# A change to a kernel

A Trainium2 kernel in raw Bass. Each change is traced through the code before it is run; then its result is given, and at the end why.

## The inputs

From the reference program:

~~~python
D_MODEL = 1024
BATCH = 1
SEQ = 128
DEPTH = 2
DEC_BATCH = 1
DEC_SEQ = 256
PAST_LEN = 128
GRID_W = 64
N_MOD = 6
EPS = 1e-6
POOL_WIDTH = 256
POOL_GROUPS = 4
POOL_GROUP_CH = POOL_WIDTH // POOL_GROUPS
POOL_WINDOWS = (2, 4, 8, 16)
SSD_WIDTH = 256
SSD_HEAD_DIM = 64
SSD_HEADS = SSD_WIDTH // SSD_HEAD_DIM
SSD_GROUPS = 2
SSD_STATE = 128
SSD_CONV = 5
SSD_CHUNK = 128
SSD_CONV_CH = SSD_WIDTH + 2 * SSD_GROUPS * SSD_STATE
ATT_HEADS = 4
ATT_HEAD_DIM = 64
ATT_QK = 2 * ATT_HEAD_DIM
ATT_V = 2 * ATT_HEAD_DIM
ATT_WIDTH = ATT_HEADS * ATT_V
Q_BLOCK = 128
ROPE_THETA = 10000.0
MIX_WIDTH = POOL_WIDTH + SSD_WIDTH + ATT_WIDTH
IN_COLS = POOL_WIDTH + SSD_WIDTH + SSD_CONV_CH + 2 * SSD_HEADS + 2 * ATT_HEADS * ATT_QK + ATT_HEADS * ATT_V
PEER_HEADS = 8
PEER_KEYS = 128
PEER_EXPERTS = PEER_KEYS * PEER_KEYS
PEER_TOPK = 16
PEER_QDIM = 256
PEER_HALF = PEER_QDIM // 2
PEER_BLOCK = 128
kernel_name = "hybrid_pool_ssd_diffattn_peer_dit_step"
~~~

The reference program's inputs, by name, type and shape:

~~~text
x_prompt: float32 [1, 128, 1024]
x_sample: float32 [1, 256, 1024]
cache_attn_k: float32 [1, 2, 128, 4, 128]
cache_attn_v: float32 [1, 2, 128, 4, 128]
state_ssd_fwd: float32 [1, 2, 4, 64, 128]
state_ssd_bwd: float32 [1, 2, 4, 64, 128]
c: float32 [1, 1024]
c_ctx: float32 [1024]
mod_w: float32 [2, 1024, 6144]
mod_b: float32 [2, 6144]
norm1_w: float32 [2, 1024]
norm2_w: float32 [2, 1024]
w_in: float32 [2, 1024, 2824]
pool_w: float32 [2, 4, 64, 64]
pool_scale: float32 [2, 256]
ssd_conv_w: float32 [2, 768, 5]
ssd_conv_b: float32 [2, 768]
ssd_A_log: float32 [2, 2, 4]
ssd_dt_bias: float32 [2, 2, 4]
ssd_D: float32 [2, 2, 4]
ssd_norm_w: float32 [2, 256]
attn_lambda: float32 [2, 4, 64]
attn_subln_w: float32 [2, 128]
w_out: float32 [2, 1024, 1024]
peer_wq: float32 [2, 1024, 2048]
peer_keys: float32 [2, 2, 8, 128, 128]
peer_u: float32 [2, 16384, 1024]
peer_v: float32 [2, 16384, 1024]
final_norm_w: float32 [1024]
~~~

## The kernel

This version passes the check below. Parts that the changes do not touch are left out, as marked.

~~~python
from contextlib import ExitStack
import numpy as np
import concourse.bass as bass
from concourse import mybir
ALU = mybir.AluOpType
ACT = mybir.ActivationFunctionType
F32 = mybir.dt.float32
U32 = mybir.dt.uint32
I32 = mybir.dt.int32
BF16 = mybir.dt.bfloat16
AX_X = mybir.AxisListType.X
P = 128
D = 1024
DB = D // P
DEPTH = 2
# ... lines 16 to 27 left out
CHUNK = 512
# ... lines 29 to 36 left out
SCORED_FROM, BEGUN_UNTIL = 80, 16
# ... lines 38 to 41 left out
DUOS = PICKS // DUO
VW_DUOS = 3
BESIDE_CHOOSING, BEHIND_CONTEXT = 25, 10
LENT_ROW, LEFT_ROWS = 8, 8
BESIDE_AHEAD = 2, 1, 2, 1, 2
UNDER_WAY = 8
CELLS = ((0, 1, 16), (1, 1, 8), (2, 2, 5), (4, 4, 3), (8, 8, 1))
PACKED = sum(rows * columns for _, rows, columns in CELLS)
NEG = -1e30
SHARED_STEP = 3
SHARED = 24
PER_CHUNK = CHUNK // P
FAR = 65536.0
BATCH = 8
RANK = 1024.0
LOWEST = -3.0e38
STEPS = 2 * DEPTH
RMS_SCALE = (0.375 * 0.5 ** (1 / 3)) ** 0.2
RMS_SEED = float(1594451496 - 2 ** 31)
RMS_CUBIC = (-10 / 3 * RMS_SCALE ** 2, 5 * RMS_SCALE ** 4)
RMS_LAST = 3 * 0.25 ** (1 / 3)
W_SLOTS = 2
W_PLACES = 5
BEHIND_PLACES = range(2 * DB * CHUNK // D, RING)
MOD_ROWS = 62
MOD_SUMS = {"first": [(0, j) for j in (2, 3, 0, 1)], "second": [(0, j) for j in (4, 5, 8, 9, 6, 7)],
            "next": [(1, j) for j in (2, 3, 0, 1, 4, 5, 8, 9, 6, 7, 10, 11)], "last": [(0, 10), (0, 11)]}
MOD_SUM_OF = {which: name for name, members in MOD_SUMS.items() for which in members}
MOD_SCALES = {"first": (0,), "second": (1,), "next": (0, 1), "last": ()}
MOD_AT = {"cum": [(0, 4), (0, 5)], "summed": [(0, 8), (0, 9)], "states": [(0, 6)], "scanned": [(0, 7), (1, 2)],
          ("head", 0): [(1, 3)], ("head", 1): [(1, 0)], ("head", 2): [(1, 1)], "mid": [(1, 4), (1, 5), (1, 8)],
          "keys": [(1, 9)], "turned": [(1, 6), (1, 7)]}
# ... lines 74 to 82 stand in the diff
MOD_LAST = [which for point in ("cum", "summed", "states") for which in MOD_BESIDE[point]]
PARTS = ((0, 4), (4, 8))
WIDEN_BEHIND = {1: (2, "mod_g1", 0), 2: (2, "mod_g1", 1), 3: (4, "mod_a", 0), 4: (4, "mod_a", 1), 5: (3, "mod_b", 0), 6: (3, "mod_b", 1)}
WQ_POINTS = (3, 7, 11, 13)
WQ_HALVES = (1, 5, 9)
SCORES_BEHIND = {True: {5: 0, 9: 1, 13: 2}, False: {}}
SCORES_FIRST = {5: 0, 7: 1}
W_IN = {"pz": (0, 512), "xb0": (512, 512), "xb1": (1024, 264), "q": (1288, 512), "k": (1800, 512), "v": (2312, 512)}
def shape_constants():
    j, i = np.arange(P)[:, None], np.arange(P)[None, :]
    parts = {
        "ident": (j == i).astype(np.float32),
        "tri": np.concatenate([(j <= i), (j >= i)], 1).astype(np.float32),
        "mask": np.concatenate([np.where(j <= i, 0.0, NEG), np.where(j >= i, 0.0, NEG)], 1),
        "ones": np.ones((P, 1)),
        "iota": np.tile(RANK * np.arange(TOPK, dtype=np.float32), (P, 1)),
        "quads": (j % QUAD == i % QUAD).astype(np.float32),
        "scales": np.stack([np.isin(j[:, 0] % QUAD // 2, ((2, 3), (8, 9))[i]) for i in range(2)], 1),
    }
    n = np.arange(2 * P)
    inv = 1.0 / (np.float32(10000.0) ** (np.arange(0, 32, 2, dtype=np.float32) / np.float32(32)))
    row = (n // GRID_W).astype(np.float32)[:, None] * inv.astype(np.float32)
    col = (n % GRID_W).astype(np.float32)[:, None] * inv.astype(np.float32)
    cos = np.concatenate([np.cos(row), np.cos(row), np.cos(col), np.cos(col)], 1)
    sin = np.concatenate([-np.sin(row), np.sin(row), -np.sin(col), np.sin(col)], 1)
    parts["cos"] = cos.reshape(2, P, 64).transpose(1, 0, 2).reshape(P, 128)
    parts["sin"] = sin.reshape(2, P, 64).transpose(1, 0, 2).reshape(P, 128)
    lam_init = [0.8 - 0.6 * float(np.exp(-0.3 * layer)) for layer in range(DEPTH)]
    parts["lam"] = np.tile(np.array([lam_init + [1.0 - x for x in lam_init]]), (P, 1))
    at, where = 0, {}
    for name, a in parts.items():
        where[name] = (at, a.shape[1])
# ... lines 115 to 141 left out
def build_pass(nc, io, where, known):
    jobs, events = known or ({}, {})
    stack = ExitStack()
    with stack:
        def sb(name, cols, dt=F32, rows=P):
            return stack.enter_context(nc.sbuf_tensor(name, [rows, cols], dt))
# ... lines 148 to 152 left out
        row_landed = [stack.enter_context(nc.semaphore(f"row_landed{n}")) for n in range(RING + W_SLOTS * DB * CHUNK // D + 42)]
        u_used = stack.enter_context(nc.semaphore("u_used"))
        v_used = stack.enter_context(nc.semaphore("v_used"))
        M = Marks(sems, events)
        mark, after = M.mark, M.after
        numbers = {}
        took = []
        x = [sb(f"x{t}", D) for t in range(3)]
        hn = [sb(f"hn{t}", D) for t in range(3)]
        mod_a, mod_b, mod_g1 = sb("mod_a", D), sb("mod_b", D), sb("mod_g1", D)
        mod_g2 = sb("mod_g2", D)
        wring = [sb(f"wring{n}", DB * CHUNK) for n in range(W_SLOTS)]
        ring = sb("ring", RING * D)
        rows = [ring[:, n * D:(n + 1) * D] for n in range(RING)]
        lent_line = sb("lent_line", 2 * D)
# ... lines 168 to 170 left out
        mod_norms = lent_line[:, D:2 * D]
# ... lines 172 to 183 left out
        h_kept = stack.enter_context(nc.psum_tensor("h_kept", [P, D], F32))
# ... lines 185 to 191 left out
        def region(at, n):
            return work[:, at:at + n]
# ... lines 194 to 197 left out
        def latent_layout(dense):
# ... lines 199 to 233 left out
            if dense:
                L.hT[1] = blocks_of(0, 8, 256)
                L.expert_acts = blocks_of(2048, SHARED, 256)
# ... lines 237 to 240 left out
                L.dense_sum = [region(8192 + t * D, D) for t in range(2)]
                L.junk = region(12824, D)
                L.products = [L.junk.bitcast(BF16)[:, j * D:(j + 1) * D] for j in range(2)]
                L.sel_t = [region(13848 + t * 384, 384) for t in range(2)]
                L.gated = [region(14616 + j * BATCH * SHARED, BATCH * SHARED) for j in range(2)]
# ... lines 246 to 278 left out
        layouts = [latent_layout(k == SHARED_STEP) if k % 2 else context_layout(k == 0) for k in range(STEPS)]
# ... lines 280 to 336 left out
        def full(*key):
            return sems["psum_full", number(key) % BANKS], number(key) // BANKS + 1
# ... lines 339 to 343 left out
        class Step:
            def __init__(self, k):
# ... lines 346 to 350 left out
                self.N = P * self.T
                self.NK = self.N + (P if self.lat else 0)
# ... lines 353 to 358 left out
        steps = [Step(k) for k in range(STEPS)]
        chunks = []
        for st in steps:
# ... lines 362 to 374 left out
            if st.dense:
                chunks += [((name, k, i), (used, k, 4 * i + 3)) for name, used in (("us", "ua"), ("vs", "vd"))
                           for i in range(SHARED // PER_CHUNK)]
# ... lines 378 to 384 left out
        for n in range(len(chunks)):
# ... lines 386 to 391 left out
            else:
                free = (2,) if chunks[n][0] == ("mod", *MOD_LATE[0]) else range(W_SLOTS)
# ... lines 394 to 398 left out
        def chunk_used(n):
            key = chunks[n][1]
            return after("mod_used", *key[1:]) if key[0] == "mod" else full(*key)
        def chunk_line(*key):
            return w_places[w_place[chunk_no[key]]][:, 0:DB * W_IN.get(key[0], (0, CHUNK))[1]]
        def chunk(*key):
            return chunk_line(*key).rearrange("p (b n) -> p b n", b=DB)
        def chunk_landed(*key):
            n = chunk_no[key]
            return w_landed[w_place[n]], 16 * w_filled[n]
        plans = gather_plans(steps)
        stream, after_step, ahead_from = [], {}, 0
        for k, plan in enumerate(plans):
            for name, events in plan.items():
                if name is None:
                    after_step[k] = len(stream)
                elif name == ("ahead", 0):
                    ahead_from = len(stream)
                for kind, ek, t, i in events:
                    if kind == "f":
                        stream.append((kind, ek, t, i))
                    elif kind in "uv":
                        stream += [(kind, ek, t, r) for r in range(i * UNIT, (i + 1) * UNIT)]
        first_v = next(key for key in stream if key[0] == "v")
        row_no = {key: n for n, key in enumerate(stream)}
        slots = [held[:, :] for held in rows]
        wide = {n: ring[:, n * D:(n + 2) * D] for n in range(0, RING, 2)}
        extra = []
        def spare(views, first, last):
            extra.append((range(len(slots), len(slots) + len(views)), first, last))
            slots.extend(views)
        def spare_line(line, n, first, last):
            for i in range(0, n - 1, 2):
                wide[len(slots) + i] = line[:, i * D:(i + 2) * D]
            spare([line[:, i * D:(i + 1) * D] for i in range(n)], first, last)
        left_from = ahead_from + LEFT_ROWS
# ... lines 435 to 446 stand in the diff
        extra.append((range(in_left + 2, in_left + 7), row_no["u", 2, 0, 0], begun))
        lent_by_step = {2: after_step[1], 3: begun}
        lent = len(slots)
        lent_from, turned_from, lent_until, turned_until = {}, {}, {}, {}
        for k in (1, 3):
            beside_rows = ("u", k - 1, 0), ("v", k - 1, 0)
            lent_from[k], lent_until[k] = row_no[*beside_rows[0], LENT_FROM], row_no[*beside_rows[1], LENT_UNTIL]
            turned_from[k], turned_until[k] = row_no[*beside_rows[0], TURNED_FROM], row_no[*beside_rows[1], TURNED_UNTIL]
        spare([hn[2][:, :], mod_g2[:, :]], lent_from[1], lent_until[1])
        spare([hn[0][:, :], hn[1][:, :]], turned_from[1], turned_until[1])
        extra.append((range(lent, lent + 2), lent_from[3], lent_until[3]))
        extra.append((range(lent + 2, lent + 4), turned_from[3], turned_until[3]))
        line_from = {k: row_no["f", k, 0, LENT_ROW] for k in (1, 3)}
        spare_line(lent_line, 2, line_from[1], row_no["u", 2, 0, 0])
        line = range(len(slots) - 2, len(slots))
        extra.append((line[1:], lent_from[3], row_no["f", 3, 0, 0]))
        extra.append((line, line_from[3], len(stream)))
        slot_of, held_before, filled, last_in, landings = [], {}, {}, {}, {}
        def last_held(i):
            return last_in.get(i, -2 if i in BEHIND_PLACES else -1)
        for n in range(len(stream)):
            free = list(range(RING)) + [i for which, first, last in extra if first <= n < last for i in which]
            if stream[n][0] == "f":
                slot = min((i for i in free if i in wide), key=lambda i: max(last_held(i), last_held(i + 1)))
                taken_now = (slot, slot + 1)
            else:
                slot = min(free, key=last_held)
                taken_now = (slot,)
            slot_of.append(slot)
            held_before[n] = sorted({last_in[i] for i in taken_now if i in last_in})
            for i in taken_now:
                last_in[i] = n
            landings[slot] = filled[n] = landings.get(slot, 0) + 1
        left_by = {after_step[STEPS - 3]: ("picked", STEPS - 3, 1),
                   left_from: ("picked", STEPS - 2, 0),
                   after_step[STEPS - 1]: ("picked", STEPS - 1, 1)}
# ... lines 483 to 498 left out
        def sums_of(k, t):
            return used_after["f" if steps[k].lat else "v", k, t, PICKS - 1]
        def norm_at(st, which):
            return 2 if st.early and which == 0 else 0
        def row(*key):
            n = row_no[key]
# ... lines 505 to 507 left out
        def _(sp):
            def load(dst, src, name, *key):
                sp.dma_start(dst, src).then_inc(*mark(name, *key, n=16))
            def load_chunk(*key):
                n = chunk_no[key]
                if w_before[n] is not None:
                    sp.wait_ge(*chunk_used(w_before[n]))
                kind = key[0]
                if kind == "mod":
                    src, at, width = io["mod_w"][key[1]], key[2] * CHUNK, CHUNK
                elif kind in ("us", "vs"):
                    src, at, width = io["peer_" + kind], key[2] * CHUNK, CHUNK
                elif kind in ("wo", "wq"):
                    src, at, width = io["w_out" if kind == "wo" else "peer_wq"][key[1] // 2], key[2] * CHUNK, CHUNK
                else:
                    src, (at, width) = io["w_in"][key[1] // 2], W_IN[kind]
                sp.dma_start(chunk_line(*key), src[:, DB * at:DB * (at + width)]).then_inc(w_landed[w_place[n]], 16)
# ... lines 525 to 530 left out
            def modulation(members):
                for which in members:
                    load_chunk("mod", *which)
# ... lines 534 to 540 left out
            for st in steps:
                k, layer = st.k, st.layer
                if st.first:
                    if k == 0:
                        modulation(MOD_SUMS["first"][2:])
                    load_chunk("q", k)
                    load_chunk("k", k)
                    if k == 0:
                        load_chunk("v", k)
# ... lines 550 to 555 left out
                elif not st.early:
                    load_chunk("q", k)
                    load_chunk("k", k)
                if k:
                    load_chunk("v", k)
                load_chunk("xb1", k)
                load_chunk("xb0", k)
# ... lines 563 to 566 left out
                load_chunk("pz", k)
                if st.lat:
                    sp.wait_ge(*after("picked", k - 1, steps[k - 1].T - 1))
                    sp.wait_ge(*after("states_out", layer))
                    sp.wait_ge(*after("h1", k, st.T - 1))
                    load(st.L.kT[:, :, st.N:st.NK], io["cached_k"][layer].rearrange("d (h n) -> d h n", h=ATT_HEADS),
                         "cache_in", layer)
                    load(st.L.v_cached, io["cache_attn_v"][0, layer].rearrange("n h d -> n (h d)"), "cache_in", layer)
                    load(st.L.enter0, io["states"][layer], "init_in", layer)
                    sp.wait_ge(*full("pz", k, st.T - 1))
                    load(st.L.band, io["band_lat"], "band_in", k)
                    if k == 1:
                        modulation(MOD_LAST)
                else:
                    sp.wait_ge(*taken("v", k, 0))
                    sp.dma_start(io["new_v"][0, layer].rearrange("n h d -> n (h d)"), st.L.v_nat[0])\
                      .then_inc(*mark("newv", layer, n=16))
                    if k == 0:
                        modulation(MOD_EARLY)
                load_chunk("wo", k, 0)
                load_chunk("wo", k, 1)
                if k == 0:
                    modulation(MOD_AT["mid"])
                    load_chunk("wq", k, 0)
                if not st.lat:
                    sp.wait_ge(*taken("st", k))
                    for d, name in enumerate(("new_f", "new_b")):
                        sp.dma_start(io[name][0, layer].rearrange("(g h) p n -> (h p) g n", g=2),
                                     st.L.enter0[:, d * 256:(d + 1) * 256].rearrange("p (g n) -> p g n", g=2))\
                          .then_inc(*mark("states_out", layer, n=16))
                sp.wait_ge(*full("o", k, st.T - 1, ATT_HEADS - 1))
                load(st.L.keysT, io["peer_keys"][layer], "keys_in", k)
                for cc in range(4):
                    if k or cc:
                        load_chunk("wq", k, cc)
                if st.dense:
                    for i in range(SHARED // PER_CHUNK):
                        load_chunk("us", k, i)
                if k == 0:
                    modulation(MOD_LATE[:1])
                    load_chunk("q", 1)
                    load_chunk("k", 1)
                    modulation(MOD_LATE[1:])
            for st in steps[-2:]:
                if st.lat:
                    sp.wait_ge(*after("h2", st.k, st.T - 1))
                else:
                    sp.wait_ge(*after("act_done", st.k, 0, PICKS // LOT - 1))
                    sp.wait_ge(v_used, used_by("v", lent_until[st.k + 1]))
                final_w = mod_a if st.lat else hn[st.X]
                load(final_w[:, :], io["final_norm_w"].rearrange("(a n) -> a n", a=1).broadcast_to([P, D]), "fw_in", st.k)
                if st.dense:
                    sp.wait_ge(*after("picked", st.k, st.T - 1))
                    load(st.L.count, io["count"], "count_in")
                    for i in range(SHARED // PER_CHUNK):
                        load_chunk("vs", st.k, i)
                for t in range(st.T):
                    sp.wait_ge(*after("y_ready", st.k, t))
                    dst = io["y_sample"][0, t * P:(t + 1) * P, :] if st.lat else io["y_prompt"][0]
                    sp.dma_start(dst, x[st.X + t][:, :]).then_inc(*mark("y_out", st.k, t, n=16))
            sp.wait_ge(*after("y_out", STEPS - 1, steps[-1].T - 1))
            sp.wait_ge(*after("newk", DEPTH - 1))
            sp.wait_ge(*after("newv", DEPTH - 1))
            sp.wait_ge(*after("states_out", DEPTH - 1))
        @block.gpsimd
        def _(pool):
            for n, (kind, k, t, r) in enumerate(stream):
                col = (steps[k].X + t) * PICKS
                if kind == "u" and r == 0:
                    pool.wait_ge(*after("indexed", k, t, 0))
                if kind == "u" and k == 0 and r == PARTS[1][0] * TOPK:
                    pool.wait_ge(*after("indexed", k, t, 1))
                if kind == "v" and r == 0:
                    pool.wait_ge(*after("picked", k, t))
                if kind == "f" and r == 0:
                    pool.wait_ge(*after("both_indexed", k, t))
                if not held_before[n] and slot_of[n] in (0, 4):
                    pool.wait_ge(*chunk_used(w_last[3 + slot_of[n] // 4]))
                if n in left_by:
# ... lines 646 to 651 stand in the diff
                    pool.wait_ge(*full("sel", SHARED_STEP, 1))
                if n == lent_from[1]:
                    pool.wait_ge(*after("h_kept", 0, 0))
                if n == turned_from[1]:
                    pool.wait_ge(*full("hT1", 1, 1, 1))
                for k_line in (1, 3):
                    if n == line_from[k_line]:
                        pool.wait_ge(v_used, sums_of(k_line - 1, 0))
                        pool.wait_ge(*after("mod_whole", "next"))
                if n == lent_from[3]:
                    pool.wait_ge(*after("mod_whole", "next"))
                    pool.wait_ge(*after("x_new", 1, 1))
                    pool.wait_ge(*after("h_kept", 2, 0))
                if n == turned_from[3]:
                    pool.wait_ge(*full("hT1", 3, 1, 1))
                for before in (stream[m] for m in held_before[n]):
                    pool.wait_ge(u_used if before[0] == "u" else v_used, used_after[before])
                if n in landed_first:
                    pool.wait_ge(*row(*stream[landed_first[n]])[1:])
                at = idx if kind == "u" else vidx
                nc.gpsimd.indirect_dma_start(
                    row(kind, k, t, r)[0], None, io["peer_both" if kind == "f" else "peer_one"],
                    bass.IndirectOffsetOnAxis(ap=at[:, col + r:col + r + 1], axis=0),
                    bounds_check=DEPTH * EXPERTS - 1 if steps[k].dense else None, oob_is_err=not steps[k].dense)\
                    .then_inc(row_landed[slot_of[n]], 16)
        @block.tensor
        def _(pe):
            mm, tr = nc.tensor.matmul, nc.tensor.transpose
            def modulation(members):
                for layer, j in members:
                    whole = MOD_SUMS[MOD_SUM_OF[layer, j]]
                    pe.wait_ge(*chunk_landed("mod", layer, j))
                    w = chunk("mod", layer, j)
# ... lines 685 to 763 left out
            def conv_project(st, blocks, key):
                pe.wait_ge(*chunk_landed(*key))
                w = chunk(*key)
                for i, bb in enumerate(blocks):
# ... lines 768 to 770 left out
                    for b in range(DB):
                        ins = mm(p[:, 0:st.N], w[:, b, i * P:(i + 1) * P], st.L.hT[0][:, b, 0:st.N],
# ... lines 773 to 809 left out
            def dense(st):
                k, T, N = st.k, st.T, st.N
# ... lines 812 to 846 left out
                for pair in range(2):
                    p = job(pe, "pl", k, pair)
                    for r in range(2):
                        g = 2 * pair + r
                        for ti in range(T):
                            ins = mm(p[64 * r:64 * r + 64, 0:N], st.L.pz[ti][:, g * 64:(g + 1) * 64],
                                     st.L.band[:, (g * T + ti) * N:(g * T + ti + 1) * N], start=(ti == 0), stop=(ti == T - 1))
                    ins.then_inc(*made("pl", k, pair))
                for pair in range(2):
                    p = job(pe, "pm", k, pair)
                    pe.wait_ge(*taken("pl", k, pair))
                    for r in range(2):
                        ins = mm(p[64 * r:64 * r + 64, 0:N], pool_w[64 * r:64 * r + 64, pair, :],
                                 st.L.pooledT[64 * r:64 * r + 64, pair, 0:N], start=True, stop=True)
# ... lines 861 to 993 left out
                def key_scores(t, i):
                    p = job(pe, "ps", k, t, i)
# ... lines 996 to 1000 left out
                    ins.then_inc(*made("ps", k, t, i))
                for b in range(16):
# ... lines 1003 to 1005 left out
                    for kb in range(DB):
                        ins = mm(p[:, 0:N], chunk("wq", k, b // 4)[:, kb, (b % 4) * P:(b % 4 + 1) * P], st.L.hT[1][:, kb, 0:N],
# ... lines 1008 to 1024 left out
                for t in range(T):
                    yield ("ps", t)
                    for name, _ in choosing(st, t):
                        yield name
                    yield ("exp", t)
# ... lines 1030 to 1039 left out
            def gather(kind, k, t, i):
# ... lines 1041 to 1045 left out
                if kind == "a":
                    p = job(pe, "ua", k, i)
                    if i % PER_CHUNK == 0:
                        pe.wait_ge(*chunk_landed("us", k, i // PER_CHUNK))
                    w, st = chunk("us", k, i // PER_CHUNK), steps[k]
                    for b in range(DB):
                        ins = mm(p[:, 0:st.N], w[:, b, i % PER_CHUNK * P:(i % PER_CHUNK + 1) * P], st.L.hT[1][:, b, 0:st.N],
# ... lines 1053 to 1060 left out
                if kind == "b":
# ... lines 1062 to 1064 left out
                    for q in range(BATCH):
                        ins = mm(p[:, q * SHARED:(q + 1) * SHARED], L.onehot[i % 2][:, q * P:(q + 1) * P],
                                 L.gated[i % 2][:, q * SHARED:(q + 1) * SHARED], start=True, stop=True)
                    ins.then_inc(*made("gd", k, t, i))
                if kind == "n":
# ... lines 1070 to 1074 left out
                    for j in range(PER_CHUNK):
                        ins = mm(p[:, :], steps[k].L.expert_acts[:, part * PER_CHUNK + j, tile * P:(tile + 1) * P],
                                 chunk("vs", k, part)[:, 2 * j + half, :], start=(j == 0), stop=(j == PER_CHUNK - 1))
                    ins.then_inc(*made("vd", k, i))
                if kind == "p":
# ... lines 1080 to 1082 left out
                    for j in range(DUO):
                        r = i * DUO + j
                        g, held = r // QUAD, row("f", k, t, r)[0]
                        for half in range(2):
                            lane = QUAD * ((g + 2 * half) % 4)
                            ins = mm(acc[half][lane:lane + QUAD, :], vw_duo(k, t, i)[:, j * QUAD:(j + 1) * QUAD],
                                     held[:, D + half * CHUNK:D + (half + 1) * CHUNK],
                                     start=(r % QUAD == 0), stop=(r % QUAD == QUAD - 1))
                        ins.then_inc(v_used, 1)
# ... lines 1092 to 1099 left out
                for pair in (0, 2):
# ... lines 1101 to 1103 left out
                    for half in range(2):
                        for j in (pair, pair + 1):
# ... lines 1106 to 1109 left out
                            if half:
                                ins.then_inc(v_used, 1)
            run_beside(steps, plans, modulation_first, opening, tile_ahead, dense, gather)
        @block.scalar
        def _(act):
            A = nc.scalar.activation
            def copy_sum(name):
                members = MOD_SUMS[name]
                if name != "first":
                    act.wait_ge(*full("modr", list(MOD_SUMS)[list(MOD_SUMS).index(name) - 1]))
                act.wait_ge(*after("mod_used", *members[-1]))
                A(mod_part[name], acc[members[0][0]][:, :], ACT.Copy).then_inc(*mark("mod_copied", name))
            def widen(st, vec, name, dst, halves=(0, 1)):
                for half in halves:
                    act.wait_ge(*full(name, st.k, vec, half))
# ... lines 1125 to 1137 left out
            def carry(dst, src, *key, scale=1.0):
                act.wait_ge(*full(*key))
                A(dst, src, ACT.Copy, scale=scale).then_inc(*take(*key))
            def middle_tap(st, b):
                act.wait_ge(*full("xb", st.k, b))
                A(st.L.conv[:, b, 0:st.N], bank("xb", st.k, b)[:, 0:st.N], ACT.Identity, scale=conv_w[:, b, 2:3],
# ... lines 1144 to 1158 left out
            def turn_h(st, which, only=None):
# ... lines 1160 to 1162 left out
                for t in range(st.T) if only is None else (only,):
                    for half in range(2):
                        if which == 0:
                            act.wait_ge(*full(name, st.k, t, half))
# ... lines 1167 to 1199 left out
            def dense(st):
                k, T, N = st.k, st.T, st.N
# ... lines 1202 to 1210 left out
                if k in lent_by_step:
                    act.wait_ge(u_used, used_by("u", lent_by_step[k]))
                    act.wait_ge(v_used, used_by("v", lent_by_step[k]))
                for b in (4, 5):
                    middle_tap(st, b)
                    carry(st.L.xraw[:, b, 2:2 + N], bank("xb", k, b)[:, 0:N], "xb", k, b)
                yield ("in", 3)
                for b in range(4):
# ... lines 1219 to 1221 left out
                    carry(st.L.xraw[:, b, 2:2 + N], bank("xb", k, b)[:, 0:N], "xb", k, b)
# ... lines 1223 to 1245 left out
                for pair in range(2):
                    carry(st.L.pooledT[:, pair, 0:N], bank("pl", k, pair)[:, 0:N], "pl", k, pair)
                if not st.lat:
                    act.wait_ge(*after("newk", st.layer))
                for pair in range(2):
                    carry(st.L.catT[:, pair, 0:N], bank("pm", k, pair)[:, 0:N], "pm", k, pair, scale=pool_s[:, pair:pair + 1])
                act.wait_ge(*after("conv_sum", k))
                A(st.L.conv[:, :, 0:N], st.L.conv[:, :, 0:N], ACT.Silu).then_inc(*mark("conv", k))
# ... lines 1254 to 1260 left out
                for t in range(T):
# ... lines 1262 to 1271 left out
                    for d in range(2):
                        act.wait_ge(*full("seg", k, t, d))
# ... lines 1274 to 1280 left out
                    if st.lat:
                        act.wait_ge(*after("decays", k))
                        act.wait_ge(*full("yo", k, t))
                        if t:
                            act.wait_ge(*full("y", k, t - 1))
# ... lines 1286 to 1292 left out
                for t in range(T):
                    for b in range(2):
                        act.wait_ge(*full("yT", k, t))
# ... lines 1296 to 1307 left out
                def turn_o(t):
                    act.wait_ge(*full("oT", k, t))
# ... lines 1310 to 1336 left out
                if st.lat:
                    act.wait_ge(u_used, used_by("u", turned_until[k]))
                    act.wait_ge(v_used, used_by("v", turned_until[k]))
# ... lines 1340 to 1344 left out
                    act.wait_ge(*after("newv", st.layer))
                turn_h(st, 1)
                for b in range(16):
                    carry(st.L.pqT[:, b, 0:N], bank("pq", k, b)[:, 0:N], "pq", k, b)
                    if b in st.scores_at:
                        i = st.scores_at[b]
                        carry(st.L.scores[:, i * 512:(i + 1) * 512], bank("ps", k, 0, i)[:, :], "ps", k, 0, i)
                    if st.halved and b in WQ_HALVES:
                        yield ("wq half", WQ_HALVES.index(b))
                    if b in WQ_POINTS:
                        yield ("wq", WQ_POINTS.index(b))
                def copy_scores(t):
                    for i in range(0 if t else len(st.scores_at), 4):
                        if t and i == 0 and not st.dense:
                            act.wait_ge(*after("picked", k, t - 1))
                        carry(st.L.scores_of[t][:, i * 512:(i + 1) * 512], bank("ps", k, t, i)[:, :], "ps", k, t, i)
                for t in range(T):
                    if t == 0 or not st.dense:
                        copy_scores(t)
                    if st.dense and t == 0:
                        copy_scores(1)
                    yield ("ps", t)
                    for name, _ in choosing(st, t):
                        yield name
                    act.wait_ge(*after("topk_diff", k, t))
                    A(st.L.best_v, st.L.best_v, ACT.Exp).then_inc(*mark("topk_exp", k, t))
                    yield ("exp", t)
            def gather(kind, k, t, i):
                if t == 0 and (kind, i) in (("v", (PICKS - SHARE) // UNIT), ("p", (PICKS - SHARE) // DUO)):
                    if k:
                        act.wait_ge(*after("x_new", k - 1, steps[k - 1].T - 1))
                    if not steps[k].lat:
# ... lines 1377 to 1382 stand in the diff
                if kind == "S":
                    act.wait_ge(*after("picked", k, 1))
                    carry(steps[k].L.sel_t[t], bank("sel", k, t)[:, 0:384], "sel", k, t)
                if kind == "e":
                    at = dots_at(k, t) + i * DUO
                    act.wait_ge(u_used, dotted_before["f", k, t, (i + 1) * DUO - 1] + 1)
                    A(dots[:, at:at + DUO], dots[:, at:at + DUO], ACT.Gelu_apprx_tanh).then_inc(*mark("gelu", k, t, i))
                if kind != "g":
                    return
                at = dots_at(k, t) + i * LOT
                act.wait_ge(*after("act_done", k, t, i))
                A(dots[:, at:at + LOT], dots[:, at:at + LOT], ACT.Gelu_apprx_tanh).then_inc(*mark("gelu", k, t, i))
            act.wait_ge(*after("cond_in"))
            A(cond[:, :], cond[:, :], ACT.Silu).then_inc(*mark("cond_ready"))
            run_beside(steps, plans, modulation_first, opening, tile_ahead, dense, gather)
        @block.vector
        def _(dve):
            V = nc.vector
            done = [0]
            def d(ins):
                done[0] += 1
                ins.then_inc(sems["v_step"], 1)
            def settle():
                dve.wait_ge(sems["v_step"], done[0])
            def inverse_rms(out, sq, n):
                w = out.shape[1]
                mean, by = root[:, 0:w], root[:, 4:4 + w]
                def squared_by_mean():
                    if w == 1:
                        d(V.scalar_tensor_tensor(by, out, mean, out, ALU.mult, ALU.mult))
                    else:
                        d(V.tensor_tensor(by, out, out, ALU.mult))
# ... lines 1415 to 1431 left out
            def add_rows(name):
                layer = MOD_SUMS[name][0][0]
                lane = of_layer(layer)
                dve.wait_ge(*full("modr", name))
# ... lines 1436 to 1452 left out
            def modulate(st, which, only=None):
                name = ("h1", "h2")[which]
                for t in range(st.T) if only is None else (only,):
                    dve.wait_ge(*after("ss", st.k, which, t))
                    col = t + norm_at(st, which)
                    inverse_rms(rstd[:, col:col + 1], ss[:, col:col + 1], D)
# ... lines 1459 to 1467 left out
            def rounds(values, which, width, top, index, t, at, fine=()):
                for r in range(2):
# ... lines 1470 to 1485 left out
                    yield ("choose", t, at + r)
# ... lines 1487 to 1494 left out
            def best_keys(st, t, first, last):
                for i in range(first, last):
                    dve.wait_ge(*taken("ps", st.k, t, i))
                yield from rounds(st.L.scores_of[t], range(4 * first, 4 * last), P, st.L.top_v, st.L.top_i, t, 0,
                                  {(0, "max"): 0, (0, "index"): 1, (1, "max"): 2} if st.halved else ())
            def choose(st, t, part=None):
# ... lines 1501 to 1566 left out
                for m in range(2):
# ... lines 1568 to 1574 left out
                    yield ("choose", t, 4 + m)
# ... lines 1576 to 1583 left out
                yield ("choose", t, 6)
# ... lines 1585 to 1587 left out
                if st.dense:
                    d(V.tensor_scalar(passed, found[0], float(SHARED), FAR, ALU.is_lt, ALU.mult))
# ... lines 1590 to 1610 left out
                yield ("choose", t, 7)
# ... lines 1612 to 1630 left out
                yield ("exp", t)
# ... lines 1632 to 1644 left out
            def dense(st):
                k, T, N = st.k, st.T, st.N
# ... lines 1647 to 1678 left out
                d(V.memset(st.L.xraw[:, :, N + 2:N + 4], 0.0))
# ... lines 1680 to 1722 left out
                for j in OTHER_TAPS:
                    for b in range(CONV_BLOCKS):
                        o, src, w = st.L.conv[:, b, 0:N], st.L.xraw[:, b, j:j + N], conv_w[:, b, j:j + 1]
# ... lines 1726 to 1735 left out
                dve.wait_ge(*full("cum", k))
# ... lines 1737 to 1755 left out
                if st.lat:
# ... lines 1757 to 1762 left out
                    dve.wait_ge(*full("st", k))
                    V.tensor_tensor(st.L.enter1, st.L.enter1, bank("st", k)[:, :], ALU.add).then_inc(*take("st", k))
                    dve.wait_ge(*taken("st", k))
                yield "xw"
                for t in range(T):
# ... lines 1768 to 1776 left out
                    if t:
                        dve.wait_ge(*full("y", k, t - 1))
                    d(V.tensor_tensor(st.L.mixed, st.L.decay[:, 0:512], st.L.decay[:, 512:1024], ALU.add))
                    settle()
                    dve.wait_ge(*full("cb", k, t))
# ... lines 1782 to 1789 left out
                    dve.wait_ge(*full("y", k, t))
# ... lines 1791 to 1800 left out
                def row_max(i):
                    t, h = heads[i]
                    for m in range(2):
                        dve.wait_ge(*full("s", k, t, h, m))
# ... lines 1805 to 1840 left out
                for t in range(T):
                    for cc in range(2):
# ... lines 1843 to 1845 left out
                        dve.wait_ge(*full("wo", k, t, cc))
# ... lines 1847 to 1855 left out
                for i in range(4):
# ... lines 1857 to 1865 left out
                    if k == 0 and i == 1:
                        for _ in choose(st, 0, 0):
                            pass
                yield ("ps", 0)
                for t in range(T):
                    if t:
                        yield ("ps", t)
                    yield from choose(st, t, None if k else 1)
            def share(k, t, q):
                if q >= 2:
                    dve.wait_ge(v_used, used_after["v", k, t, (q - 1) * SHARE - 1])
                elif ("v", k, t, 0) != first_v:
                    dve.wait_ge(v_used, sums_of(*previous_tile(steps, k, t)))
# ... lines 1879 to 1883 left out
            def weigh(k, t, i):
# ... lines 1885 to 1888 left out
                if t * DUOS + i >= VW_DUOS:
                    t_before, i_before = divmod(t * DUOS + i - VW_DUOS, DUOS)
                    dve.wait_ge(v_used, used_after["f", k, t_before, (i_before + 1) * DUO - 1])
                else:
                    dve.wait_ge(v_used, sums_of(*previous_tile(steps, k, 0)))
# ... lines 1894 to 1896 left out
            def finish_tile(st, t, squares):
# ... lines 1898 to 1904 left out
                inverse_rms(rstd[:, 3:4], ss[:, 3:4], D)
# ... lines 1906 to 1909 left out
            def gather(kind, k, t, i):
# ... lines 1911 to 1921 left out
                elif kind == "f":
# ... lines 1923 to 1927 left out
                    V.tensor_tensor_reduce(st.L.products[i % 2] if st.dense else held[:, 0:D], held[:, 0:D], h_kept[:, :], 1.0, 0.0,
                                           ALU.mult, ALU.add, dots[:, at:at + 1]).then_inc(u_used, 1)
                elif kind == "b":
                    L, own = st.L, slice(i * BATCH, (i + 1) * BATCH)
                    if t == 0 and i == 0:
                        dve.wait_ge(*after("count_in"))
                        dve.wait_ge(*full("ua", k, SHARED - 1))
                    if i == 0:
                        dve.wait_ge(*taken("sel", k, t))
                    if t or i >= 2:
                        dve.wait_ge(*full("gd", k, *divmod(t * (P // BATCH) + i - 2, P // BATCH)))
                    first, second, share_of = (L.sel_t[t][:, m * P:(m + 1) * P][:, own].unsqueeze(2) for m in range(3))
                    to_all, to_shared = [P, BATCH, P], [P, BATCH, SHARED]
                    gated = L.gated[i % 2].rearrange("p (q n) -> p q n", q=BATCH)
                    d(V.tensor_tensor(gated, L.count[:, 0:SHARED].unsqueeze(1).broadcast_to(to_shared),
# ... lines 1943 to 1947 left out
                elif kind == "d":
                    dve.wait_ge(*full("gd", k, t, i))
                    at = t * P + i * BATCH
                    of_batch = st.L.expert_acts[:, :, at:at + BATCH]
                    V.tensor_tensor(of_batch, of_batch,
                                    bank("gd", k, t, i)[:, 0:BATCH * SHARED].rearrange("p (q n) -> p n q", q=BATCH), ALU.mult)\
                        .then_inc(*take("gd", k, t, i))
                elif kind == "N":
                    part, tile, half = i // 4, i // 2 % 2, i % 2
                    to = st.L.dense_sum[tile][:, half * CHUNK:(half + 1) * CHUNK]
                    dve.wait_ge(*full("vd", k, i))
# ... lines 1959 to 1962 left out
                elif kind == "F":
                    dve.wait_ge(*taken("vd", k, SHARED - 1))
# ... lines 1965 to 1998 left out
                elif kind == "x":
                    dve.wait_ge(v_used, sums_of(k, t))
# ... lines 2001 to 2005 left out
                    for to in (0, 64):
                        xt = x[n][to:to + 64, CHUNK:D]
# ... lines 2008 to 2024 left out
def choosing(st, t):
    if not st.halved:
        return [(("choose", t, i), w) for i, w in enumerate((15, 10, 9, 5, 8, 3, 5, 10))]
    points = (("fine", 0, 4), ("fine", 1, 4), ("choose", 0, 4), ("fine", 2, 4), ("choose", 1, 4), ("choose", 2, 6),
              ("choose", 3, 3), ("fine", 3, 6), ("choose", 4, 2.5), ("choose", 5, 2.5), ("fine", 4, 2.5), ("choose", 6, 2.5),
              ("fine", 5, 4), ("choose", 7, 1))
    return [((kind, t, i), w) for kind, i, w in points]
def pauses_of(st):
# ... lines 2033 to 2052 left out
    for t in range(T):
        names += [(("ps", t), 6)]
        names += choosing(st, t)
        names += [(("exp", t), 2)]
    return names
BESIDE_CHOICE = {("choose", 0, 0): "u0", ("choose", 0, 1): "u1", ("choose", 0, 2): "u2", ("choose", 0, 3): "u3",
                 ("choose", 0, 4): "u4", ("choose", 0, 6): "u5", ("choose", 0, 7): "u6"}
# ... lines 2060 to 2062 left out
BESIDE_LATENT = {
    ("in", 2): "u0 u1 u2", ("in", 3): "u3 u4 u5", ("in", 4): "u6 u7 u8 u9", "dt": "u10 u11", "conv": "u12 u13",
    ("decay", 0): "u14 u15", ("mixed", 0): "g0 u16", ("seg", 0): "w0 s0 s1", ("decay", 1): "u17",
    ("segs", 1): "v0", ("mixed", 1): "v1 u18", ("seg", 1): "u19",
    ("head", 0): "v2", ("head", 1): "v3", ("head", 2): "v4 v5", ("head", 3): "s2 v6", ("head", 4): "v7 v8",
    ("head", 5): "s3 v9", ("head", 6): "v10", "ends": "v11 v12", "wo": "u20 u21",
    ("part", 0): "u22", ("mid", 0): "u23", ("mid", 1): "u24 u25", ("wq", 0): "u26 u27", ("wq", 1): "u28 u29",
    ("wq", 2): "u30 u31 g1 v13", ("wq", 3): "w1 s4 v14", ("ps", 0): "v15 v16", ("choose", 0, 0): "v17",
    ("choose", 0, 1): "s5 v18 v19", ("choose", 0, 2): "v20", ("choose", 0, 3): "v21", ("choose", 0, 6): "v22", ("choose", 0, 7): "v23",
    ("choose", 1, 0): "s6 v24 v25", ("choose", 1, 1): "v26 v27", ("choose", 1, 2): "s7 v28 v29",
    ("choose", 1, 3): "v30 v31", ("exp", 1): "x0"}
BESIDE_OPENING = {"h": "u0 u1", ("in", 0): "u2 u3 u4", ("in", 1): "u5", ("in", 2): "u6 u7", ("in", 3): "u8 u9", ("in", 4): "u10"}
def beside_latent(st, early):
    texts = BESIDE_LATENT | BESIDE_EARLY if early else BESIDE_LATENT | BESIDE_OPENING | {"dt": "u11"}
    return {name: [(word[0], st.k, 0, int(word[1:])) for word in text.split()] for name, text in texts.items()}
def events_two(st):
    events = []
    for n in range(st.T * DUOS + 1):
        t, i = divmod(n, DUOS)
        before = (st.k, *divmod(n - 1, DUOS))
        if t < st.T:
            if i * DUO % QUAD == 0:
                events.append(("h", st.k, t, i * DUO // QUAD))
            events.append(("f", st.k, t, i * DUO))
        if n:
            events += [("m", *before), ("p", *before)]
        if n and n % DUOS == 0:
            events.append(("x", st.k, t - 1, 0))
        if t < st.T:
            events += [("f", st.k, t, i * DUO + 1), ("e", st.k, t, i)]
    return events
EARLY = 30
def with_dense(k, events):
    batches = P // BATCH
# ... lines 2097 to 2105 stand in the diff
    for event in events:
        out.append(event)
        if event[0] == "p":
            duos += 1
            while queue and queue[0][0] <= duos:
                out.append(queue.pop(0)[1])
    assert not queue
    return out + [("y", k, 1, 0)]
def spread(plan, names, events):
    whole, so_far, done = sum(w for _, w in names), 0.0, 0
    for name, weight in names:
        so_far += weight
        upto = int(len(events) * so_far / whole + 1e-6)
        plan.setdefault(name, [])
        plan[name] = plan[name] + events[done:upto]
        done = max(done, upto)
def gather_plans(steps):
    plans, left = [], []
    for k in range(len(steps) + 1):
        names = pauses_of(steps[k]) if k < len(steps) else []
        labels = [name for name, _ in names]
        plan = {}
        def part(first, last):
            return names[labels.index(first):labels.index(last) + 1]
        if k and k < len(steps) and steps[k].T == 2:
            beside = beside_latent(steps[k - 1], steps[k].early)
            plan = {name: beside.get(name, []) for name in labels}
            left = events_two(steps[k])
            if steps[k].dense:
                first = 0
                for name in labels:
                    plan[name] = plan[name] + [("a", k, 0, i) for i in range(first, first + ACTS_AT.get(name, 0))]
                    first += ACTS_AT.get(name, 0)
                left = with_dense(k, left)
            plan["exp", 1] = plan["exp", 1] + left[:EARLY]
            left = left[EARLY:]
        elif k and k < len(steps):
# ... lines 2143 to 2145 left out
            spread(plan, part(("ps", 0), ("exp", 0)), left[dots:most])
# ... lines 2147 to 2160 left out
BEFORE = {("mid", 0): ("start",), ("wq", 0): ("h",), ("ps", 0): (("in", 0), ("in", 1))}
# ... lines 2162 to 2197 left out
def laid_out(inputs):
# ... lines 2199 to 2203 left out
    shared = inputs["peer_u"][DEPTH - 1][:SHARED * P].T.reshape(DB, P, SHARED // PER_CHUNK, CHUNK)
    arrays["peer_us"] = shared.transpose(1, 2, 0, 3).reshape(P, SHARED * D)
    arrays["peer_vs"] = inputs["peer_v"][DEPTH - 1][:SHARED * P].reshape(SHARED, P, D).transpose(1, 0, 2).reshape(P, SHARED * D)
# ... lines 2207 to 2262 left out
~~~

## The check

Each version is built for the chip and then run in the instruction-level simulator with its race detector on. The run must end, and the outputs must be finite and agree with the reference within bounds. A version can fail by a data race, a semaphore race, a deadlock, NaN or inf, wrong values, a read of memory that it has not written, or a refusal by the build. The simulator fills memory that was never written with NaN and refuses most reads of bytes that still belong to an earlier tile.

## Change 1, to the kernel above

~~~diff
--- before.py
+++ after.py
@@ -74,9 +74,7 @@
 MOD_BESIDE = {"cum": [(1, 10)], "summed": [(1, 11), (0, 10)], "states": [(0, 11)]}
 def mod_at(*points):
     return [which for point in points for which in MOD_AT[point]]
-ACTS_AT = {("choose", 0, 0): 1, ("choose", 0, 1): 1, ("choose", 0, 2): 1, ("choose", 0, 3): 1, ("choose", 0, 4): 1,
-           ("choose", 0, 5): 1, ("choose", 0, 6): 1, ("choose", 0, 7): 1, ("exp", 0): 1, ("choose", 1, 4): 2,
-           ("choose", 1, 5): 2, ("choose", 1, 6): 2, ("choose", 1, 7): 2}
+ACTS_AT = {}
 ACTS_BESIDE = sum(ACTS_AT.values())
 MOD_EARLY = mod_at("cum", "summed", "states", "scanned", ("head", 0), ("head", 1), ("head", 2))
 MOD_LATE = mod_at("keys", "turned")
@@ -435,12 +433,13 @@
         spare_line(region(10288, 4 * D), 4, after_step[STEPS - 3], ahead_from - 1)
         spare_line(region(10288 + 4 * D, 4 * D), 4, after_step[STEPS - 3], row_no["u", STEPS - 2, 0, 0])
         spare_line(region(2 * D, 8 * D), 8, left_from, row_no["u", STEPS - 2, 0, 0])
-        acts_used, sel_used = row_no["f", STEPS - 1, 0, 28], row_no["f", STEPS - 1, 0, 14]
+        acts_used, sel_used = row_no["f", STEPS - 1, 0, 52], row_no["f", STEPS - 1, 0, 14]
         spare_line(wring[1], DB * CHUNK // D, acts_used, len(stream))
         spare_line(region(10 * D, 2 * D), 2, after_step[STEPS - 1], len(stream))
         spare_line(region(16 * D, 2 * D), 2, sel_used, len(stream))
         in_beside, in_left = RING, RING + 8
-        scored = {k: row_no["v", k - 1, 0, SCORED_FROM] for k in (1,)}
+        scored = {k: row_no["v", k - 1, 0, SCORED_FROM] for k in (1, 3)}
+        spare([region(n * D, D) for n in range(4, 8)], scored[3], after_step[STEPS - 1])
         begun = row_no["u", 2, 0, BEGUN_UNTIL]
         extra.append((range(in_beside, in_beside + 2), scored[1], after_step[1]))
         extra.append((range(in_left + 2, in_left + 8), scored[1], after_step[1]))
@@ -646,6 +645,8 @@
                     pool.wait_ge(*after(*left_by[n]))
                 if n == scored[1]:
                     pool.wait_ge(*full("ps", 1, 1, 3))
+                if n == scored[3]:
+                    pool.wait_ge(*full("ps", 3, 1, 3))
                 if n == acts_used:
                     pool.wait_ge(*full("ua", SHARED_STEP, SHARED - 1))
                 if n == sel_used:
@@ -1377,6 +1378,8 @@
                         act.wait_ge(v_used, used_by("v", lent_until[k + 1]))
                     widen(steps[k], 5, "mod_g2", mod_g2)
                 if kind == "a":
+                    if i == 0:
+                        act.wait_ge(v_used, sums_of(k - 1, 0))
                     act.wait_ge(*full("ua", k, i))
                     A(steps[k].L.expert_acts[:, i, :], bank("ua", k, i)[:, 0:steps[k].N], ACT.Gelu_apprx_tanh)\
                         .then_inc(*take("ua", k, i))
@@ -2097,9 +2100,9 @@
     queue = [(0.5 + i, ("a", k, 0, ACTS_BESIDE + i)) for i in range(SHARED - ACTS_BESIDE)]
     queue += [(1 + t, ("S", k, t, 0)) for t in range(2)]
     for j in range(2 * batches):
-        queue += [(9 + 1.25 * j, ("b", k, *divmod(j, batches))), (10.2 + 1.25 * j, ("d", k, *divmod(j, batches)))]
+        queue += [(26 + 1.05 * j, ("b", k, *divmod(j, batches))), (27 + 1.05 * j, ("d", k, *divmod(j, batches)))]
     for i in range(SHARED):
-        queue += [(52 + 2.6 * i, ("n", k, 0, i)), (53 + 2.6 * i, ("N", k, 0, i))]
+        queue += [(63 + 2.3 * i, ("n", k, 0, i)), (64 + 2.3 * i, ("N", k, 0, i))]
     queue += [(118 + t, ("F", k, t, 0)) for t in range(2)] + [(121, ("y", k, 0, 0))]
     queue.sort(key=lambda item: item[0])
     out, duos = [], 0
~~~

### Trace

1. Hunks in order.
   - `ACTS_AT = {}`: `ACTS_BESIDE` goes from 9 + 8 = 17 to 0. No "a" event (PE job `ua`, ScalarE Gelu into `expert_acts`) remains beside the choosing of step 3.
   - `acts_used` moves from row f 28 to f 52. It gates the reuse of `wring[1]` as gather slots.
   - `scored` gains key 3. Four new one-row slots `region(n * D, D)`, n = 4..7, are open from row v 2,0,80 to `after_step[3]`.
   - Pool gains a wait `full("ps", 3, 1, 3)` at `scored[3]`.
   - ScalarE gains `act.wait_ge(v_used, sums_of(k - 1, 0))` before act 0.
   - "b"/"d" and "n"/"N" events of `with_dense` move later.

2. New slots, bytes. With D = 1024 they cover columns 4096..8191 of `work`. `L.expert_acts = blocks_of(2048, SHARED, 256)` covers 2048..8191, so they overlay acts 8..23. Could an "f" row (two wide) land there before `after_step[3]`, given that `plan["exp", 1]` holds the first 30 events of step 3? An "f" row picks only `i in wide`. The new slots come from `spare`, not `spare_line`, so they are not in `wide`. Only v rows 80..127 of step 2 can take them.

3. Release of those slots to the acts. `sums_of(2, 0)` is `used_after["v", 2, 0, 127]`, so ScalarE waits until every v row of step 2 has been used before it writes act 0. Later acts follow on the same in-order engine. That closes the write after read. The row semaphores number RING + 2·4 + 42 = RING + 50. The slots are RING + 8 + 8 + 4 + 2 + 2 + 4 + 4 + 2 = RING + 34, which is enough. `lent` and `line` are taken from `len(slots)`, and `in_left` counts only slots appended before the new ones, so no reference to a slot goes wrong.

4. What lived at 4096..8191 before row v 80? The lines that place `pqT` and the scores of the dense layout are left out. A `pqT` of 16 blocks of 256 is 4096 columns and would fit exactly. The Pool wait on the last `ps` product would cover its readers. This stays unproved but points to no fault.

5. Could Pool's new wait hang? Row v 80 is the first of unit v20, listed at `("choose", 0, 2)` (the `BESIDE_EARLY` overrides are left out). ScalarE copies the tile-1 scores of the dense step by `copy_scores(1)` before `("ps", 0)`, so it needs all `ps` products before then. The PE lines that make them are left out. Nothing printed makes a cycle here.

6. Late queue. The acts stand at 0.5 + i, so act 23 follows the "p" of duo 23 (rows 46, 47). Row 52 belongs to duo 26, so PE reaches act 23 without row 52. "b" starts at 26, after act 23. The last "d" is at 27 + 1.05·31 = 59.55, before the first "n" at 63. The last "N" is at 64 + 2.3·23 = 116.9, before "F" at 118. The order is sound.

7. What went with the removed block? The acts also consume weight chunks: `chunks += [((name, k, i), (used, k, 4 * i + 3)) ...]`. Chunk `us` i is therefore released by `full("ua", 3, 4i+3)`. There are SHARED / PER_CHUNK = 24 / 4 = 6 `us` chunks, loaded back to back by SP: `for i in range(SHARED // PER_CHUNK): load_chunk("us", k, i)`. Each runs `sp.wait_ge(*chunk_used(w_before[n]))` first. `W_PLACES` is 5, so six consecutive chunks cannot all follow non-`us` chunks: at least one waits for another `us` chunk's acts. With the printed default `range(W_SLOTS)`, two places, us2 waits for act 3, us3 for act 7, us4 for act 11 and us5 for act 15.

8. Who needs SP after that loop? In SP's program the next block is `for st in steps[-2:]`, whose first member is step 2. It loads the final norm weight, `load(final_w[:, :], ..., "fw_in", st.k)`. SP executes its waits in program order, so `fw_in` of step 2 is not issued until all `us` loads are. Its reader is the finishing of step 2's tile. `BESIDE_LATENT` puts that as `("exp", 1): "x0"`, the only "x" event of step 2. The "x" branch and `finish_tile` are partly left out, but step 2 must there produce what `y_ready` announces for `y_prompt`, and that needs the norm weight.

9. Is any act now reachable before that x0? `plan["exp", 1] = plan["exp", 1] + left[:EARLY]` puts x0 first and the step 3 events after it. In `with_dense`, queue items are released only after a "p" event: `if event[0] == "p": duos += 1`, then items up to `duos`. Act 0 at 0.5 needs duos = 1, so it comes after the first "p". On PE that "p" multiplies by `vw_duo(k, t, i)`, which the "m" event of VectorE (`weigh`) makes. "m" follows "f" and x0 in VectorE's order.

10. By hand. VectorE is at x0 of step 2 and needs `fw_in` 2. SP is at us2 (at the latest us5), waiting for `full("ua", 3, 3)` or a later act. PE is at the "p" of duo 0 of step 3, with act 0 behind it, waiting for VectorE's weights. VectorE's "m" of duo 0 stands behind x0. The cycle closes, and no engine outside it can raise any of these semaphores.

11. Check against the passing version. There, 17 acts (0..16) came at `("choose", 0, 0)` .. `("choose", 1, 7)`, all before `("exp", 1)`. Act 15 releases us3's place, which is just what us5 needs under two places. Act 16 reads us4, which lands once act 11 is done. SP then passes the loop and issues `fw_in` before x0 needs it. The removed table was therefore what let SP reach that load, and the count agrees with two places.

12. Could a hidden branch for places (lines 386 to 391) save it? The pigeonhole of step 7 holds for any assignment over five places, and every act is behind the first "p". So the cycle does not depend on that branch. It depends only on x0 waiting for the norm weight.

13. Weighing. The new slots are guarded by the `ps` wait on one side and the `v_used` wait on the other; their one open point is the unseen layout. The SP / VectorE / PE cycle does not depend on timing and is met on every schedule, around the end of step 3's choosing. The forecast is a hang.

Verdict before the run: it deadlocks (chance of passing: 6 in 100).

### Result

The version deadlocked.

~~~text
DeadlockException: Deadlock detected!
simulate(): machine quiescent with 7 timeline(s) still parked — deadlock:
  Core 0: PE waits for DVE, DVE waits for SP, SP waits for PE.
  Core 0: PE is stuck at I-9458 (EventSemaphore, just before kernel.py:1089): acc_free (Sem155) is 3 and must be >= 4. DVE I-17161 (EventSemaphore, just before kernel.py:1921) would add 1, but comes 1 instruction after I-17159, where DVE is stuck; 2 more instructions would add to it.
  Core 0: DVE is stuck at I-17159 (TensorScalarPtr, kernel.py:1910): fw_in (Sem120) is 0 and must be >= 16. SP I-258 (DMACopy, kernel.py:509) would add 16, but comes 5 instructions after I-249, where SP is stuck; 1 more instruction would add to it.
  Core 0: SP is stuck at I-249 (DMACopy, kernel.py:523): psum_full1 (Sem171) is 98 and must be >= 100. PE I-9477 (Matmult, kernel.py:1060) would add 1, but comes 17 instructions after I-9458, where PE is stuck; 20 more instructions would add to it.
  Core 0: PL is stuck at I-4149 (EventSemaphore, just before kernel.py:673): v_used (Sem243) is 512 and must be >= 513. PE I-9460 (Matmult, kernel.py:1089) would add 1, but comes 2 instructions after I-9458, where PE is stuck; 255 more instructions would add to it.
  Core 0: ACT is stuck at I-12168 (Activation, kernel.py:1392): u_used (Sem242) is 512 and must be >= 514. DVE I-19552 (ISA, kernel.py:1931) would add 1, but comes 21 instructions after I-17159, where DVE is stuck; 255 more instructions would add to it.
~~~

## Trying a fix

Steps 7 to 10 found this cycle: SP at I-249 needs psum_full1 at 100, DVE at I-17159 needs fw_in. PE, however, waits for acc_free 4, not weights. A repair must issue step 2's `fw_in` before the `us` loads; the acts can stay late.

~~~diff
--- before.py
+++ after.py
@@ -528,4 +528,12 @@
                     sp.wait_ge(*taken("oT", last.k, last.T - 1))
                 load(par[:, 0:456], io["params"][layer], "par_in", layer)
+            def load_final(st):
+                if st.lat:
+                    sp.wait_ge(*after("h2", st.k, st.T - 1))
+                else:
+                    sp.wait_ge(*after("act_done", st.k, 0, PICKS // LOT - 1))
+                    sp.wait_ge(v_used, used_by("v", lent_until[st.k + 1]))
+                final_w = mod_a if st.lat else hn[st.X]
+                load(final_w[:, :], io["final_norm_w"].rearrange("(a n) -> a n", a=1).broadcast_to([P, D]), "fw_in", st.k)
             def modulation(members):
                 for which in members:
@@ -600,4 +608,5 @@
                         load_chunk("wq", k, cc)
                 if st.dense:
+                    load_final(steps[k - 1])
                     for i in range(SHARED // PER_CHUNK):
                         load_chunk("us", k, i)
@@ -609,10 +618,5 @@
             for st in steps[-2:]:
                 if st.lat:
-                    sp.wait_ge(*after("h2", st.k, st.T - 1))
-                else:
-                    sp.wait_ge(*after("act_done", st.k, 0, PICKS // LOT - 1))
-                    sp.wait_ge(v_used, used_by("v", lent_until[st.k + 1]))
-                final_w = mod_a if st.lat else hn[st.X]
-                load(final_w[:, :], io["final_norm_w"].rearrange("(a n) -> a n", a=1).broadcast_to([P, D]), "fw_in", st.k)
+                    load_final(st)
                 if st.dense:
                     sp.wait_ge(*after("picked", st.k, st.T - 1))
~~~

Step 2's norm weight now needs only `act_done` and `v_used`, neither of which depends on a `us` chunk, so x0 can finish and release the accumulators. Both waits guarding `hn[2]` move with the load, and `fw_in` still counts step 2 before step 3. The `us` loads start later, but the acts wait for landing. The remaining risk is the unrun end of step 3: late acts, banks, `vs` chunks and hidden layout. Chance of passing: 80 in 100.

The patched version passed the check.

The run confirms that the circle is gone and that the late acts, `vs` loads and new slots run to the end in the simulator; the patched version was not run on a chip. The patch cures the fault and keeps the change. It gives up the early start of the first `us` loads; `load_final` could likely follow two of them, so the try's "must" is too strict: the weight has to be issued only before the first `us` load that waits for an act. "Needs only" is false: earlier SP waits, such as `full("o", ...)`, also precede `fw_in`.

## Why change 1 failed

The rule is in the code and the message: waits that engines meet in program order must not close a circle. Before the change, 17 acts stood beside the choosing, ahead of x0; if the `us` chunks have two places, those acts freed the places that SP's loop needed. Pool and ScalarE were only starved. A chip would hang too, since the Trainium skill ("Debugging Trainium Hangs") names unsatisfiable semaphore waits as a cause of hangs.

The trace in hindsight. The forecast was right, and steps 7 to 10 reached the cause. One detail of step 10 is false: PE "waiting for VectorE's weights". PE was stuck on `acc_free`, whose next increment also lies behind DVE's wait, so the cycle stands. Step 8's open point, that x0 needs the norm weight, is settled by DVE's wait on `fw_in`. Step 5's doubt is settled as well: Pool had passed the new `ps` wait and stood at v_used 513. Step 4 was a guess about left-out layout; the patched version passes with the same four slots, which settles it for the simulator only. Step 7's two places for `us` rest on a partly left-out branch; the message does not name the chunk.

To carry over. When compute that frees buffer places is moved later, list every load queued behind the loads that wait for those places on the same in-order engine, and check whether the moved compute itself depends on one of them.
